# A change to a kernel

A Trainium2 kernel in raw Bass. Each change is traced through the code before it is run; then its result is given, and at the end why.

## The inputs

From the reference program:

~~~python
D_MODEL = 1024
BATCH = 1
SEQ = 512
DEPTH = 1
D_MIX = D_MODEL
ATTN_HEADS = 8
HEAD_DIM = 64
D_ATTN = ATTN_HEADS * HEAD_DIM
CONV_GROUPS = 8
D_CONV = D_MIX - D_ATTN
CONV_WIDTH = 3
IDX_HEADS = 8
IDX_DIM = 64
MAX_TOPK = 256
Q_BLOCK = 128
PEER_HEADS = 8
PEER_KEYS = 128
PEER_EXPERTS = PEER_KEYS * PEER_KEYS
PEER_HALF = 128
PEER_QDIM = 2 * PEER_HALF
PEER_TOPK = 16
EPS = 1e-6
SPLITS = [D_ATTN, D_ATTN, D_ATTN, D_CONV, D_CONV, D_CONV, IDX_HEADS * IDX_DIM, IDX_DIM, IDX_HEADS]
D_IN = sum(SPLITS)
CHUNK = 64
A_HEADS = 8
A_HEAD_DIM = 64
A_WIDTH = A_HEADS * A_HEAD_DIM
A_LEFT_CHUNKS = 8
A_BAND = (A_LEFT_CHUNKS + 1) * CHUNK
A_REL_CLIP = 256
A_N_REL = (CHUNK - 1) + A_REL_CLIP + 1
B_HEADS = 4
B_HEAD_DIM = 128
B_WIDTH = B_HEADS * B_HEAD_DIM
B_CONV = 4
C_WINDOWS = (2, 4, 8, 16)
C_GROUPS = 4
C_GROUP_DIM = 128
C_WIDTH = C_GROUPS * C_GROUP_DIM
N_BRANCH = 3
D_IN_2 = 3 * A_WIDTH + 4 * B_WIDTH + 2 * B_HEADS + C_WIDTH + N_BRANCH * D_MODEL
MOE_GROUPS = 4
def setup_inputs(seed=0):
    out = dict(first_inputs(seed))
    for name, value in second_inputs(seed + 1).items():
        if name != "x":
            out[name + "_2"] = value
    for name, value in third_inputs(seed + 2).items():
        if name != "x":
            out[name + "_3"] = value
    return out
def setup_inputs(seed=0):
    import zlib
    import numpy as np
    out = dict(_drawn_inputs(seed))
    spreads = {}
    factors = {'q_norm_w': 4.012,
     'k_norm_w': 4.426,
     'conv_b': 3.709,
     'gdn_dt_bias_2': 5.288,
     'norm_gain_3': 8.0,
     'w_in_3': 5.509,
     'b_forget_3': 8.0,
     'fox_qk_gain_3': 8.0,
     'moba_qk_gain_3': 8.0,
     'swa_qk_gain_3': 8.0,
     'sinks_3': 64.0,
     'w_out_3': 5.464,
     'rel_bias_3': 8.0}
    for name, (base, spread) in spreads.items():
        noise = np.random.default_rng([zlib.crc32(name.encode()), seed]).standard_normal(out[name].shape)
        drawn = base * np.exp(spread * noise) if base else spread * noise
        out[name] = __import__('jax').numpy.asarray(drawn.astype(out[name].dtype))
    for name, factor in factors.items():
        out[name] = (out[name] * factor).astype(out[name].dtype)
    return out
~~~

## The kernel

This version passes the check below. Parts that the changes do not touch are left out, as marked.

~~~python
import math
from contextlib import ExitStack
import numpy as np
import concourse.bass as bass
from concourse import mybir
ALU = mybir.AluOpType
ACT = mybir.ActivationFunctionType
AX = mybir.AxisListType.X
F32 = mybir.dt.float32
U32 = mybir.dt.uint32
I32 = mybir.dt.int32
F32R = mybir.dt.float32r
P = 128
L = 512
NT = L // P
D = 1024
# ... lines 17 to 20 left out
BANK = 512
class Stage:
# ... lines 23 to 32 left out
    def ps(self, name, shape=(P, BANK)):
# ... lines 34 to 43 left out
class Chain:
    def __init__(self, eng, sem):
        self.eng, self.sem, self.n = eng, sem, 0
    def step(self, ins):
        self.n += 1
        ins.then_inc(self.sem, 1)
    def join(self):
        if self.n:
            self.eng.wait_ge(self.sem, self.n)
    def __call__(self, ins):
        self.step(ins)
        self.join()
def tile(t):
    return slice(t * P, (t + 1) * P)
# ... lines 58 to 66 left out
def store_all(nc, tag, pairs):
    with Stage(nc, tag) as st:
        stored = st.sem("stored")
        with nc.Block(no_gpsimd_drain=True) as block:
            @block.sync
            def _(sp):
                for dst, src in pairs:
                    sp.dma_start(dst, src).then_inc(stored, 16)
                sp.wait_ge(stored, 16 * len(pairs))
# ... lines 76 to 84 left out
PH, PK, PT = 8, 128, 16
TAKEN = -3e38
def retrieval(nc, A, C, arena, h2, h2T, out, x, gate):
    E, R, G, FEW = PH * PT, 10, NT * PH, 4
    N = G * PT
    KB, NQ, AHEAD = 1024, 2 * PH, 10
    pqT, skT = arena.at(16 * KB, "pqT", [P, NQ, L]), arena.at(48 * KB, "skT", [P, NQ, PK])
    s = arena.at(56 * KB, "s", [P, 2, NQ, PK])
    gate_row = arena.at(16 * KB, "gate_row", [P, D])
    w_raw = arena.at(64 * KB, "w_raw", [P, 2, KD, P])
    woven = {0: (10,), 1: (11,), 2: (12,), 3: (13,), 4: (14, 15)}
    scores_after = {1: 5, 3: 6, 4: 7}
    with Stage(nc, "peer") as st:
        experts = st.sb("experts", [P, 2, PT], U32)
        weights = st.sb("weights", [P, 2, PT])
        v = st.sb("v", [P, 2, PT])
        ix = st.sb("ix", [P, 2, PT], U32)
        ixf = st.sb("ixf", [P, 2, PT])
        combo = st.sb("combo", [P, PT * PT])
        ts = st.sb("ts", [P, 2, PT])
        pos = st.sb("pos", [P, PT], U32)
        part = st.sb("part", [P, 2, PT], U32)
        partf = st.sb("partf", [P, 2, PT])
        pick = st.sb("pick", [P, 2, PT, PT])
        ef = st.sb("ef", [P, 2, PT])
        shift = st.sb("shift", [P, 2, PT])
        z = st.sb("z", [P, 1])
        uv = st.sb("uv", [P, R, 2, D])
        act_in = st.sb("act_in", [P, 2, PT])
# ... lines 114 to 119 stand in the diff
        chosen = st.sem("experts_chosen")
        uv_in = [st.sem(f"uv_in{i}") for i in range(R)]
        dotted, gelued, softened, weighed = st.sem("dotted"), st.sem("gelued"), st.sem("softened"), st.sem("weighed")
        diagonal, added, stored, gate_in = st.sem("diagonal"), st.sem("added"), st.sem("stored"), st.sem("gate_in")
        def place(n):
            return n // E, n % E
        def of_head(n):
            return n // PT % 2, n % PT
        with nc.Block(no_gpsimd_drain=True) as block:
            @block.sync
            def _(sp):
                for m in range(NQ):
                    if m >= 2:
                        sp.wait_ge(multiplied, m - 1)
                    sp.dma_start(w_raw[:, m % 2], A["peer_wq"][:, tile(m)].rearrange("(k p) n -> p k n", p=P))\
                        .then_inc(w_in[m % 2], 16)
                    if m == 1:
                        sp.dma_start(skT[:, :, :], A["subkeys_T"]).then_inc(sk_in, 16)
                sp.wait_ge(scored, PH + 4 * (NT - 1))
                sp.dma_start(gate_row[:, :], gate.broadcast_to([P, D])).then_inc(gate_in, 16)
            @block.gpsimd
            def _(pool):
                for g in range(G):
                    pool.wait_ge(chosen, g + 1)
                    for n in range(g * PT, (g + 1) * PT):
                        side, i = of_head(n)
                        if n >= R:
                            pool.wait_ge(added, n - R + 1)
                        pool.indirect_dma_start(uv[:, n % R, :, :].rearrange("p a d -> p (a d)"), None, A["peer_uv"],
                                                bass.IndirectOffsetOnAxis(ap=experts[:, side, i:i + 1], axis=0))\
                            .then_inc(uv_in[n % R], 16)
            @block.tensor
            def _(pe):
                def product(m, k):
                    if k == 0:
# ... lines 155 to 161 stand in the diff
                def first_scores(h):
# ... lines 163 to 189 stand in the diff
                    if m >= 2 and m % 2 == 0:
                        first_scores(m // 2 - 1)
                first_scores(AHEAD // 2 - 1)
                for h in range(PH):
# ... lines 194 to 200 stand in the diff
                        first_scores(scores_after[h])
# ... lines 202 to 211 stand in the diff
            def _(act):
                def scores(t):
                    if t >= 2:
# ... lines 215 to 221 stand in the diff
                    nc.scalar.activation(shift[:, g % 2, :], shift[:, g % 2, :], ACT.Exp).then_inc(exped, 1)
                def gelu(q):
                    side, i = of_head(q * FEW)
                    act.wait_ge(dotted, (q + 1) * FEW)
                    nc.scalar.activation(act_in[:, side, i:i + FEW], act_in[:, side, i:i + FEW], ACT.Gelu_apprx_tanh)\
                      .then_inc(gelued, 1)
                def diagonals(q):
                    act.wait_ge(weighed, q + 1)
                    for n in range(q * FEW, (q + 1) * FEW):
                        side, i = of_head(n)
                        if n >= 4:
                            act.wait_ge(added, n - 3)
                        nc.scalar.activation(diag[:, n % 4, :], C["ident"], ACT.Copy, scale=weights[:, side, i:i + 1])\
# ... lines 235 to 244 stand in the diff
                    if m >= 3 and m % 2 == 1:
                        first_scores(m // 2 - 1)
                    if m == 4:
                        exponentials(0)
                first_scores(AHEAD // 2 - 1)
                for g in range(G):
                    t, h = divmod(g, PH)
                    for i in range(PT // FEW):
                        q = g * (PT // FEW) + i
                        gelu(q)
                        diagonals(q)
                        if i == 2 and g + 1 < G:
                            exponentials(g + 1)
                        if i == 2 and g < PH:
                            for m in woven.get(g, ()):
                                query_moved(m)
                    if g < PH and g in scores_after:
                        first_scores(scores_after[g])
                    if g == 5:
                        scores(1)
                    if h == 5 and 1 <= t < NT - 1:
                        scores(t + 1)
            @block.vector
            def _(dve):
                chain = Chain(dve, done)
                def top16(rows):
                    for a in range(2):
                        for src, values, indices in rows:
                            chain.step(nc.vector.max(values[:, 8 * a:8 * a + 8], src))
                            yield
                        chain.join()
                        for src, values, indices in rows:
                            chain.step(nc.vector.max_index(indices[:, 8 * a:8 * a + 8], values[:, 8 * a:8 * a + 8], src))
                            yield
                        chain.join()
                        if a == 0:
                            for src, values, indices in rows:
                                chain.step(nc.vector.match_replace(src, values[:, 0:8], src, TAKEN))
                                yield
                            chain.join()
                def keys(g):
                    t, h = divmod(g, PH)
                    dve.wait_ge(moved, PH + 4 * (t - 1) + h // 2 + 1 if t else h + 1)
                    yield from top16([(s[:, t % 2, 2 * h + a, :], v[:, a, :], ix[:, a, :]) for a in range(2)])
                    chain.step(nc.vector.tensor_copy(ixf[:, :, :], ix[:, :, :]))
                    nc.vector.tensor_tensor(combo[:, :].rearrange("p (i j) -> p i j", i=PT),
                                            v[:, 0, :].unsqueeze(2).broadcast_to([P, PT, PT]),
                                            v[:, 1, :].unsqueeze(1).broadcast_to([P, PT, PT]),
# ... lines 293 to 301 left out
                    for a in range(2):
                        chain.step(nc.vector.tensor_tensor(
                            pick[:, a], partf[:, a, :].unsqueeze(2).broadcast_to([P, PT, PT]),
                            C["iota16"].unsqueeze(1).broadcast_to([P, PT, PT]), ALU.is_equal))
                        yield
                    chain.join()
                    for a in range(2):
                        chain.step(nc.vector.tensor_tensor(
                            pick[:, a], pick[:, a], ixf[:, a, :].unsqueeze(1).broadcast_to([P, PT, PT]), ALU.mult))
                        yield
                    chain.join()
                    chain(nc.vector.reduce_sum(ef[:, :, :], pick[:, :, :, :], AX))
                    yield
                    chain(nc.vector.scalar_tensor_tensor(ef[:, 0], ef[:, 0], float(PK), ef[:, 1], ALU.mult, ALU.add))
# ... lines 316 to 329 left out
                    dve.wait_ge(softened, g + 1)
                def weigh(q):
                    side, i = of_head(q * FEW)
                    few = slice(i, i + FEW)
                    dve.wait_ge(gelued, q + 1)
                    nc.vector.tensor_tensor(weights[:, side, few], weights[:, side, few], act_in[:, side, few],
                                            ALU.mult).then_inc(weighed, 1)
                def dot(n):
                    t, m = place(n)
                    side, i = of_head(n)
                    dve.wait_ge(uv_in[n % R], 16 * (n // R + 1))
                    nc.vector.tensor_tensor_reduce(uv[:, n % R, 0, :], uv[:, n % R, 0, :], h2[:, t, :], 1.0, 0.0,
                                                   ALU.mult, ALU.add, act_in[:, side, i:i + 1]).then_inc(dotted, 1)
# ... lines 343 to 350 stand in the diff
                    chain(nc.vector.tensor_tensor(x[:, t, :], x[:, t, :], out[:, t, :], ALU.add))
                    yield
                def finish(steps):
                    for _ in steps:
                        pass
                finish(keys(0))
                for g in range(G):
                    t, h = divmod(g, PH)
                    coming = keys(g + 1) if g + 1 < G else iter(())
                    for i in range(PT):
                        n = g * PT + i
# ... lines 362 to 386 stand in the diff
    with Stage(nc, "firsts") as st:
        arena = Arena(nc, st, 175 * KB)
        c_col, eps, iw = st.sb("c_col", [P, KD]), st.sb("eps", [P, 1]), st.sb("iw", [P, NT, HEADS])
        cw, cb, cgain, again = st.sb("cw", [P, 4, 3]), st.sb("cb", [P, 4]), st.sb("cgain", [P, 4]), st.sb("again", [P, 4])
        qk_gain, best = st.sb("qk_gain", [P, 2]), st.sb("best", [P, NT, 8])
        sums, halves, roots = st.sb("sums", [P, NT]), st.sb("halves", [P, 2, NT]), st.sb("roots", [P, NT])
        n_works = NT * HEADS
        top, total, yrs = st.sb("top", [P, n_works]), st.sb("total", [P, n_works]), st.sb("yrs", [P, 2, P])
        hn, iqT, ikT = arena.at(0, "hn", [P, NT, D]), arena.at(0, "iqT", [P, 4, L]), arena.at(8 * KB, "ikT", [P, L])
        rel, rsq, iwT = arena.at(10 * KB, "rel", [P, 2, L]), arena.at(14 * KB, "rsq", [P, L]), arena.at(14 * KB, "iwT", [P, L])
        h2 = arena.at(0, "h2", [P, NT, D])
        mod = arena.at(16 * KB, "mod", [P, 4, D])
# ... lines 399 to 402 left out
        ada_first = arena.at(72 * KB, "ada_first", [P, 8, 4, BANK])
        qkT, v_tm, sel = (arena.at(72 * KB, "qkT", [P, 8, L]), arena.at(88 * KB, "v_tm", [P, NT, DA]),
                          arena.at(96 * KB, "sel", [P, NT, L]))
        h2T = arena.at(72 * KB, "h2T", [P, KD, L])
# ... lines 407 to 411 left out
        acc_first, acc_last = arena.at(152 * KB + 128, "acc_first", [P, 2, BANK]), arena.at(0, "acc_last", [P, 2, BANK])
        ada_raw, tsq = arena.at(164 * KB + 128, "ada_raw", [P, 2, BANK]), arena.at(168 * KB + 128, "tsq", [P, 4, P])
        norm_row = arena.at(170 * KB + 128, "norm_row", [P, D])
        w1_at = {2: 136, 3: 144, 0: 152, 1: 160}
        w1 = {kp: (arena.at(a * KB, f"w1_high{kp}", [P, 2, BANK], F32R), arena.at((a + 4) * KB, f"w1_low{kp}", [P, 2, BANK], F32R))
# ... lines 417 to 420 left out
        closing = [dict(src=A["w_out"][2 * P * kp:2 * P * kp + 2 * P, BANK * half:BANK * half + BANK], kb=2, w=BANK,
# ... lines 422 to 445 left out
        big, mid, spare, side = ([st.ps(f"{n}{i}") for i in range(2)] for n in ("acc", "mid", "spare", "side"))
        all_banks = (*big, *mid, *spare, *side)
        half0_banks, half1_banks = (*side, *big), (*mid, *spare)
# ... lines 449 to 468 left out
        COLS = [2 * BANK, 3 * BANK, 0, BANK] + [BANK * i for i in (4, 5, 8, 9, 6, 7, 10, 11)]
# ... lines 470 to 482 left out
        def column(j, n=1):
            return slice(COLS[j], COLS[j] + BANK)
        def mod_row(j):
            half = slice(BANK * (j % 2), BANK * (j % 2) + BANK)
            if j < 4:
                return mod1[:, 1 - j // 2, half]
            return mod[:, ROW[COLS[j] // BANK], half]
# ... lines 490 to 522 left out
        def ada_tensor(pe):
            yield -200.0
            pe.wait_ge(c_ready, 1)
            for j in range(4):
                if j >= 2:
                    pe.wait_ge(ada_out, j - 1)
                for k in range(KD):
                    if k % 4 == 0:
                        pe.wait_ge(ada1_in[2 * j + k // 4], 16)
                    mm = nc.tensor.matmul(side[j % 2][:, :], c_col[:, k:k + 1].broadcast_to([P, P]),
                                          ada_first[:, 2 * j + k // 4, k % 4, :], start=(k == 0), stop=(k == KD - 1))
                mm.then_inc(ada_done, 1)
            for j in range(4, N_ADA):
# ... lines 536 to 542 left out
                nc.tensor.matmul(side[j % 2][:, :], C["ones"], ada_acc(j), start=True, stop=True).then_inc(ada_done, 1)
        def ada_vector(dve):
# ... lines 545 to 547 left out
            for j in range(N_ADA):
# ... lines 549 to 569 left out
                dst, bank = mod_row(j), side[j % 2][:, :]
                if j < 2 or j in (6, 7):
# ... lines 572 to 574 left out
                    nc.vector.tensor_tensor(dst, dst, norm_row[:, BANK * (j % 2):BANK * (j % 2) + BANK], ALU.mult)\
# ... lines 576 to 588 left out
        def turned_part(t, half):
            return (slice(None), slice(4 * half, 4 * half + 4), tile(t))
# ... lines 591 to 677 left out
        def products(pe):
            for p, piece in enumerate(pieces[:HALF1]):
# ... lines 680 to 710 left out
                rows = slice(0, piece["w"])
                for k in range(KD):
                    if k == 4:
                        yield (starts[p] + ends[p]) / 2
                    for r, (a, b) in enumerate(three_products((hT[0][:, k, :], hT[1][:, k, :]), (wh[:, k, :], wl[:, k, :]))):
                        mm = nc.tensor.matmul(bank[rows, :], b, a, start=(k == 0 and r == 0), stop=(k == KD - 1 and r == 2))
# ... lines 717 to 841 left out
        def half_of(h):
            return slice(HD * (h % 2), HD * (h % 2) + HD)
# ... lines 844 to 861 left out
        def rel_vector(dve):
# ... lines 863 to 881 left out
            chain.join()
            for r in range(TOPK // 8):
# ... lines 884 to 886 left out
                chain.join()
# ... lines 888 to 891 left out
                chain.join()
# ... lines 893 to 896 left out
            chain.join()
# ... lines 898 to 912 left out
        turned, moved, mixed, scaled = (st.sem(n) for n in ("turned", "turned_moved", "mixed", "scaled"))
        soft_chain = st.sem("soft_chain")
        def soft_tensor(pe):
# ... lines 916 to 918 left out
            for key, what, n in sorted(later):
# ... lines 920 to 933 left out
                else:
                    pe.wait_ge(moved, n + 1)
# ... lines 936 to 940 left out
        def soft_scalar(act):
# ... lines 942 to 944 left out
            for key, what, n in sorted(later):
# ... lines 946 to 951 left out
                else:
                    act.wait_ge(turned, n + 1)
                    nc.scalar.activation(probs[:, n % 2, 0:keys], mid[n % 2][:, 0:keys], ACT.Copy).then_inc(moved, 1)
# ... lines 955 to 993 left out
        def spare_bank(*job):
            if job == ("sums", "k"):
                return side[1]
# ... lines 997 to 1016 left out
        def spare_tensor(pe):
            later = [(key, 0, job, i) for key, job, i in jobs if job != "sums"]
            later += [(done_key(*group_of_norm[b]) + 2.0, 1, "square", b) for b in range(8)]
            for key, _, what, i in sorted(later):
# ... lines 1021 to 1051 left out
                elif what == "spread":
                    pe.wait_ge(inverted, i // 4 + 1)
                    rows32 = slice(32 * (i % 4), 32 * (i % 4) + 32)
# ... lines 1055 to 1156 left out
        def closed_vector(dve):
# ... lines 1158 to 1162 left out
            for key, what, t in sorted(later):
                yield key
                if what < 2:
                    n = NT * what + t
                    part = slice(BANK * what, BANK * what + BANK)
# ... lines 1168 to 1185 left out
                else:
                    dve.wait_ge(h2_turned, t + 1)
                    nc.vector.tensor_copy(h2T[turned_part(NT - 1, 1)], four(half0_banks[t % 4])).then_inc(h2_last, 1)
        def closed_scalar(act):
# ... lines 1190 to 1195 left out
            for key, what, t in sorted(later):
                yield key
                if what < 2:
# ... lines 1199 to 1202 left out
                    nc.scalar.activation(tsq[:, :, :].rearrange("p b q -> p (b q)"), x[:, t, BANK * what:BANK * what + BANK],
# ... lines 1204 to 1208 left out
                else:
# ... lines 1210 to 1212 left out
                    nc.scalar.activation(h2T[turned_part(t, half)], four(half0_banks[n % 4]), ACT.Copy).then_inc(h2_moved, 1)
# ... lines 1214 to 1242 left out
        return arena.base, h2, h2T
def first_block(nc, A, C, x):
    KB = 1024
    with Stage(nc, "first") as blk:
        gate2 = nc.dram_tensor("gate2_row", (1, D), F32, kind="Internal").ap()
        base, h2, h2T = first_mixer(nc, A, C, x, gate2)
        clear_spent_semaphores(nc)
        with Stage(nc, "ffn") as ffn:
# ... lines 1251 to 1253 left out
            retrieval(nc, A, C, arena, h2, h2T, out, x, gate2)
CH = 64
A_CLIP = 256
BH, BD = 4, 128
# ... lines 1258 to 1334 left out
def mixers(nc, A, C, x):
    W = A["w_in_2"]
    KB = 1024
    with Stage(nc, "mixers") as st:
# ... lines 1339 to 1342 left out
        lin, rows, cw = st.sb("lin", [P, NT, 2 * BH]), st.sb("rows", [P, 2 * BH]), st.sb("cw", [P, 12, 4])
# ... lines 1344 to 1395 left out
        plan = [([dict(src=W[:, COL["beta"]:COL["beta"] + 2 * BH], kb=KD, w=2 * BH, X=xT, groups=[("ab", 0)])], 0.0),
# ... lines 1397 to 1403 left out
                ([dict(src=A["w_out_2"][2 * P * kp:2 * P * kp + 2 * P, BANK * half:BANK * half + BANK], kb=2, w=BANK, X=yT_parts,
# ... lines 1405 to 1425 left out
        big = [st.ps(f"acc{i}") for i in range(2)]
# ... lines 1427 to 1480 left out
        def products(pe):
            ready = {"o2": (pooled_low, 4), "o0": (band_low, 4), "o1": (delta_low, BH)}
            for p, piece in enumerate(pieces):
# ... lines 1484 to 1490 left out
                for i, (name, m) in enumerate(piece["groups"]):
# ... lines 1492 to 1519 left out
                    else:
                        at_col = slice(P * i, P * i + P)
# ... lines 1522 to 1636 left out
        def rows_closed(dve):
            for n in range(2 * NT):
# ... lines 1639 to 1642 left out
                part = x[:, t, BANK * half:BANK * half + BANK]
# ... lines 1644 to 1650 left out
        def small_loads(sp):
            yield -90.0
            sp.dma_start(cw[:, :, :], A["gdn_conv_col"]).then_inc(small_in, 16)
            sp.dma_start(rows[:, 0:BH], A["a_log"].broadcast_to([P, BH])).then_inc(small_in, 16)
            sp.dma_start(rows[:, BH:], A["dt_bias"].broadcast_to([P, BH])).then_inc(small_in, 16)
# ... lines 1656 to 1677 left out
        def pool_vector(dve):
# ... lines 1679 to 1682 left out
            for i in range(4):
# ... lines 1684 to 1687 left out
                chain.join()
# ... lines 1689 to 1723 left out
        turned, moved, mixed, scaled = st.sem("turned"), st.sem("turned_moved"), st.sem("mixed"), st.sem("scaled")
# ... lines 1725 to 1731 left out
        def band_tensor(pe):
# ... lines 1733 to 1745 left out
            for key, what, n in sorted(later):
                h, t = works[n]
                half, keys = slice(64 * (h % 2), 64 * (h % 2) + 64), keys_of(n)
# ... lines 1749 to 1762 left out
                else:
                    pe.wait_ge(moved, n + 1)
# ... lines 1765 to 1776 left out
        def band_scalar(act):
# ... lines 1778 to 1786 left out
            for key, what, n in sorted(later):
# ... lines 1788 to 1793 left out
                else:
# ... lines 1795 to 1797 left out
                    nc.scalar.activation(probsT[:, n % 2, 0:keys], mid[n % 2][:, 0:keys], ACT.Copy).then_inc(moved, 1)
# ... lines 1799 to 1844 left out
        def decay_vector(dve):
# ... lines 1846 to 1850 left out
            nc.vector.tensor_tensor(a, a, rows[:, BH:].unsqueeze(1).broadcast_to([P, NT, BH]), ALU.add).then_inc(for_act, 1)
# ... lines 1852 to 1870 left out
            nc.vector.scalar_tensor_tensor(g[:, :, :], a, -1.0, rows[:, 0:BH].unsqueeze(1).broadcast_to([P, NT, BH]),
# ... lines 1872 to 1874 left out
            for c in range(2):
                half = slice(CH * c, CH * c + CH)
# ... lines 1877 to 1881 left out
        def decay_scalar(act):
# ... lines 1883 to 1886 left out
            nc.scalar.activation(rows[:, 0:BH], rows[:, 0:BH], ACT.Exp).then_inc(from_act, 1)
# ... lines 1888 to 1925 left out
        def conv_vector(dve):
# ... lines 1927 to 1933 left out
            for key, what, i in sorted(later):
                yield key
                if what == 0:
# ... lines 1937 to 1941 left out
                    chain.join()
# ... lines 1943 to 1999 left out
        def delta_tensor(pe, s):
            d, heads = stream_sems[s], range(SH * s, SH * s + SH)
            one, two = own[s]
            def cols(h, part=0):
                return slice(SW * part + P * (h - SH * s), SW * part + P * (h - SH * s) + P)
            for t in range(NT):
# ... lines 2006 to 2056 left out
                for c in range(2):
                    half, toks = slice(CH * c, CH * c + CH), slice(4 + P * t + CH * c, 4 + P * t + CH * c + CH)
# ... lines 2059 to 2082 left out
        def delta_scalar(act, s):
            d, hs = stream_sems[s], slice(SH * s, SH * s + SH)
# ... lines 2085 to 2087 left out
            for t in range(NT):
# ... lines 2089 to 2109 left out
                for c in range(2):
                    half = slice(CH * c, CH * c + CH)
# ... lines 2112 to 2126 left out
        def delta_vector(dve, s):
            d, heads, hs = stream_sems[s], range(SH * s, SH * s + SH), slice(SH * s, SH * s + SH)
# ... lines 2129 to 2132 left out
            def cols(h, part=0):
                return slice(SW * part + P * (h - SH * s), SW * part + P * (h - SH * s) + P)
# ... lines 2135 to 2138 left out
            for t in range(NT):
# ... lines 2140 to 2142 left out
                for h in heads:
                    ins = nc.vector.tensor_scalar(dec[:, h, :], one[:, cols(h)], gc[:, t, h:h + 1], 0.0,
                                                  ALU.subtract, ALU.max)
                    if h == SH * s + SH - 1:
                        chain.join()
# ... lines 2148 to 2158 left out
                chain.join()
# ... lines 2160 to 2166 left out
                chain.join()
# ... lines 2168 to 2178 left out
                chain.join()
                for h in heads:
                    chain.step(nc.vector.tensor_scalar(k_tm[:, h, :], k_tm[:, h, :], kdf[:, t, h:h + 1], None, ALU.mult))
                for j in range(LV):
                    yield hop(s, t, 12 + 4 * j)
                    dve.wait_ge(d["pe"], base + 5 + 2 * j)
                    chain.join()
# ... lines 2186 to 2200 left out
                for c in range(2):
                    half = slice(CH * c, CH * c + CH)
                    yield hop(s, t, 32 + 4 * c)
                    dve.wait_ge(d["pe"], base + 15 + 2 * c)
                    if c == 0 and t == 0:
                        chain.join()
# ... lines 2207 to 2211 left out
                    for h in heads:
                        ins = nc.vector.scalar_tensor_tensor(S[:, h, :], S[:, h, :], egl[:, t, c, h:h + 1],
                                                             two[:, cols(h)], ALU.mult, ALU.add)
                        if h == SH * s + SH - 1:
                            chain.join()
# ... lines 2217 to 2267 left out
def routing(nc, A, C, x, st, f, rows):
    NL = GROUPS + NE
    raw, xg, ob, banks, wts, over, rows_in, rows_out, w_slot = (f[n] for n in ("raw", "xg", "ob", "banks", "wts", "over", "rows_in",
# ... lines 2271 to 2273 left out
    w_raw, w_high, w_low = st.sb("w_raw", [P, KD, NL]), st.sb("rw_high", [P, KD, NL], F32R), st.sb("rw_low", [P, KD, NL], F32R)
# ... lines 2275 to 2279 left out
    hits, before, pos, count = (st.sb(n, s) for n, s in (("hits", [P, NT, NE]), ("before", [P, NT, NE]), ("pos", [P, NT, NE]),
                                                         ("count", [P, NE])))
# ... lines 2282 to 2292 left out
    def turned_part(t, half):
        return (slice(None), slice(4 * half, 4 * half + 4), tile(t))
    def four(bank):
        return bank[:, :].rearrange("p (k t) -> p k t", k=4)
    def rows_vector(dve):
        chain = Chain(dve, ln_chain)
# ... lines 2299 to 2303 left out
        for i, (what, t) in enumerate(order):
# ... lines 2305 to 2316 left out
            else:
# ... lines 2318 to 2320 left out
                nc.vector.tensor_tensor(xT[1][turned_part(t, half)], four(banks[n]),
                                        xT[0][turned_part(t, half)].bitcast(F32), ALU.subtract).then_inc(x_low, 1)
    def rows_scalar(act):
# ... lines 2324 to 2326 left out
        for i, (what, t) in enumerate(order):
# ... lines 2328 to 2343 left out
            else:
# ... lines 2345 to 2347 left out
                nc.scalar.activation(xT[0][turned_part(t, half)], four(banks[n]), ACT.Copy).then_inc(x_high, 1)
    def rows_tensor(pe):
        for n in range(2 * NT):
# ... lines 2351 to 2353 left out
            for b in range(4):
                tr = nc.tensor.transpose(banks[n][:, tile(b)], x[:, t, tile(4 * half + b)], C["ident"])
            tr.then_inc(turned, 1)
    def router_scalar(act):
        yield 9.5
        act.wait_ge(router_loaded, 32)
        nc.scalar.activation(w_high[:, :, :], w_raw[:, :, :], ACT.Copy).then_inc(w_rounded, 1)
# ... lines 2361 to 2364 left out
        nc.scalar.activation(lgT[0:NL, :], banks[0][0:NL, :], ACT.Copy).then_inc(copied, 1)
# ... lines 2366 to 2369 left out
    def router_tensor(pe):
# ... lines 2371 to 2373 left out
        for k in range(KD):
            for r, (a, b) in enumerate(three_products((xT[0][:, k, :], xT[1][:, k, :]), (w_high[:, k, :], w_low[:, k, :]))):
                mm = nc.tensor.matmul(banks[0][0:NL, :], b, a, start=(k == 0 and r == 0), stop=(k == KD - 1 and r == 2))
        mm.then_inc(routed, 1)
        pe.wait_ge(copied, 1)
        for t in range(NT):
            tr = nc.tensor.transpose(banks[1][:, NL * t:NL * t + NL], lgT[0:NL, tile(t)], C["ident"][0:NL, 0:NL])
        tr.then_inc(lg_turned, 1)
        pe.wait_ge(hits_ready, 1)
        nc.tensor.matmul(banks[3][:, 0:P], C["ones"], C["all_cum"], start=True, stop=True)
        flat = hits[:, :, :].rearrange("p t e -> p (t e)")
        nc.tensor.matmul(banks[2][:, 0:NT * NE], C["all_cum"], flat, start=True, stop=True)
        nc.tensor.matmul(banks[2][:, NT * NE:2 * NT * NE], C["ones"], flat, start=True, stop=True).then_inc(cum_done, 1)
        pe.wait_ge(at_ready, 1)
        for c in range(2 * NT):
            mm = nc.tensor.matmul(banks[4][:, 0:4 * NE], at_slot[:, c, :], filled[:, c, :], start=(c == 0), stop=(c == 2 * NT - 1))
        mm.then_inc(slots_made, 1)
    def router_vector(dve):
        chain = Chain(dve, chain_sem)
# ... lines 2393 to 2399 left out
        nc.vector.tensor_tensor(w_low[:, :, :], w_raw[:, :, :], w_high[:, :, :].bitcast(F32), ALU.subtract).then_inc(w_rest, 1)
        yield 40.0
        dve.wait_ge(lg_turned, 1)
        chain(nc.vector.tensor_tensor(lg[:, :, :], banks[1][:, 0:NT * NL].rearrange("p (t n) -> p t n", t=NT),
# ... lines 2404 to 2407 left out
        chain.join()
# ... lines 2409 to 2412 left out
        chain.join()
# ... lines 2414 to 2420 left out
        chain.join()
# ... lines 2422 to 2425 left out
        chain.join()
# ... lines 2427 to 2441 left out
        chain.join()
# ... lines 2443 to 2447 left out
        within = banks[2][:, 0:NT * NE].rearrange("p (t e) -> p t e", t=NT)
        in_tile = banks[2][:, NT * NE:2 * NT * NE].rearrange("p (t e) -> p t e", t=NT)
# ... lines 2450 to 2457 left out
        nc.vector.tensor_tensor(at_slot, banks[3][:, 0:P].unsqueeze(1).broadcast_to([P, 2 * NT, P]),
# ... lines 2459 to 2470 left out
        of_slot = banks[4][:, 0:4 * NE].rearrange("p (f e) -> p f e", f=4)
# ... lines 2472 to 2479 left out
    with nc.Block(no_gpsimd_drain=True) as block:
        @block.sync
        def _(sp):
            sp.dma_start(ob[:, 0, :], A["ln1_g"].broadcast_to([P, D])).then_inc(rows_loaded, 16)
            sp.dma_start(ob[:, 1, :], A["ln1_b"].broadcast_to([P, D])).then_inc(rows_loaded, 16)
            sp.dma_start(w_raw[:, :, :], A["router_w"].rearrange("(k p) n -> p k n", p=P)).then_inc(router_loaded, 16)
# ... lines 2486 to 2491 left out
            for i, n in enumerate(("ln2_g", "ln2_b", "norm_gain_3")):
                sp.dma_start(rows[:, i, :], A[n].broadcast_to([P, D])).then_inc(last_loaded, 16)
# ... lines 2494 to 2513 left out
def slotted_experts(nc, A, C, x, wts, over, rows):
    FB, HP, RAW, RING, XG = FF // P, KD // 2, 6, 3, 4
    x_rows = nc.dram_tensor("x_rows", (L, D), F32, kind="Internal").ap()
    results = nc.dram_tensor("results", (2 * L, D), F32, kind="Internal").ap()
# ... lines 2518 to 2735 left out
def expert_layers(nc, A, C, x, wts, over, results):
    FB, DC = FF // P, D // BANK
    with Stage(nc, "experts") as st:
# ... lines 2739 to 2750 left out
        down_done, added, _ = st.sem("down_done"), st.sem("added"), None
        ND = NT * DC
        banks = (*up[0], *up[1], *down)
        with nc.Block(no_gpsimd_drain=True) as block:
            @block.vector
            def _(dve):
                with dve.If(dve.value_load(over[0:1, 0:1], min_val=0, max_val=1) > 0):
                    nc.vector.memset(y[:, :, :], 0.0).then_inc(y_clear, 1)
                    dve.wait_ge(y_clear, 1)
                    with dve.Fori(0, NE // 2) as i:
                        for b in range(2):
# ... lines 2762 to 2765 left out
                            for n in range(ND):
# ... lines 2767 to 2769 left out
                                nc.vector.scalar_tensor_tensor(ys, down[n % 4][:, :], wts[:, t, bass.ds(2 * i + b, 1)], ys,
                                                               ALU.mult, ALU.add).then_inc(added, 1)
                    dve.wait_ge(added, NE * ND)
# ... lines 2773 to 2801 left out
            def _(act):
                with act.If(act.value_load(over[0:1, 0:1], min_val=0, max_val=1) > 0):
                    for k in range(KD):
                        act.wait_ge(x_turned, k + 1)
                        nc.scalar.activation(xT[:, k, :], banks[k][:, :], ACT.Copy).then_inc(x_moved, 1)
# ... lines 2807 to 2812 left out
            def _(pe):
                with pe.If(pe.value_load(over[0:1, 0:1], min_val=0, max_val=1) > 0):
                    def expert(e, b, first):
# ... lines 2816 to 2828 left out
                        for n in range(ND):
                            t, j = divmod(n, DC)
                            if n >= 4 or not (first and b == 0):
                                pe.wait_ge(added, (2 * e + b) * ND + n - 3)
# ... lines 2833 to 2847 left out
def second_block(nc, A, C, x):
    mixers(nc, A, C, x)
    rows = last_rows(nc)
# ... lines 2851 to 2885 left out
def third_block(nc, A, C, x, out, results, rows):
    W = A["w_in_3"]
    KB = 1024
    with Stage(nc, "third") as st:
# ... lines 2890 to 2943 left out
        big, mid, spare, sb_bank = ([st.ps(f"{n}{i}") for i in range(2)] for n in ("acc", "mid", "spare", "stick"))
# ... lines 2945 to 2947 left out
        part_used, out_done, closed, stored = st.sem("part_used"), st.sem("out_done"), st.sem("closed"), st.sem("stored")
# ... lines 2949 to 3447 left out
        turned, moved, mixed, scaled, sunk = (st.sem(n) for n in ("turned", "turned_moved", "mixed", "scaled", "sunk"))
# ... lines 3449 to 3453 left out
        def soft_tensor(pe):
# ... lines 3455 to 3457 left out
            for key, what, n in sorted(later):
# ... lines 3459 to 3470 left out
                else:
                    pe.wait_ge(moved, n + 1)
# ... lines 3473 to 3477 left out
        def soft_scalar(act):
# ... lines 3479 to 3481 left out
            for key, what, n in sorted(later):
# ... lines 3483 to 3490 left out
                else:
                    act.wait_ge(turned, n + 1)
                    nc.scalar.activation(probs[:, n % 2, 0:keys], mid[n % 2][:, 0:keys], ACT.Copy).then_inc(moved, 1)
# ... lines 3494 to 3520 left out
        sb_masked, sb_turned, sb_moved, sb_mixed, sb_stored = (st.sem("sb_" + n) for n in ("masked", "turned", "moved",
# ... lines 3522 to 3608 left out
        def rows_out(sp_queue):
            for n in range(2 * NT):
# ... lines 3611 to 3613 left out
                sp_queue.dma_start(out[tile(t), BANK * half:BANK * half + BANK], x[:, t, BANK * half:BANK * half + BANK])\
                  .then_inc(stored, 16)
        with nc.Block(no_gpsimd_drain=True) as block:
            @block.sync
            def _(sp_queue):
                weave(weights_in(sp_queue), loads(sp_queue), rows_out(sp_queue))
                sp_queue.wait_ge(stored, 16 * 2 * NT)
# ... lines 3621 to 3671 left out
def program(nc, A, out, blocks=(1, 2, 3)):
    Stage.spent.clear()
    with Stage(nc, "all") as top:
# ... lines 3675 to 3680 left out
        if 2 in blocks:
            results, rows = second_block(nc, A, C, x)
# ... lines 3683 to 3702 left out
~~~

## The check

Each version is built for the chip and then run in the instruction-level simulator with its race detector on. The run must end, and the outputs must be finite and agree with the reference within bounds. A version can fail by a data race, a semaphore race, a deadlock, NaN or inf, wrong values, a read of memory that it has not written, or a refusal by the build. The simulator fills memory that was never written with NaN and refuses most reads of bytes that still belong to an earlier tile.

## Change 1, to the kernel above

~~~diff
--- before.py
+++ after.py
@@ -114,6 +114,7 @@
         diag = st.sb("diag", [P, 4, P])
         banks = [st.ps(f"s{i}") for i in range(4)]
         acc = [[st.ps(f"acc{i}{j}") for j in range(2)] for i in range(2)]
+        upper, lower = slice(64, P), slice(0, 64)
         w_in, sk_in, multiplied, q_moved = [st.sem(f"wq_in{i}") for i in range(2)], st.sem("sk_in"), st.sem("multiplied"), st.sem("q_moved")
         scored, moved = st.sem("scored"), st.sem("scores_moved")
         shifted, exped, used, done = st.sem("shifted"), st.sem("exponentials"), st.sem("scores_used"), st.sem("chain")
@@ -155,7 +156,7 @@
                         pe.wait_ge(w_in[m % 2], 16 * (m // 2 + 1))
                         if m >= 2:
                             pe.wait_ge(q_moved, m - 1)
-                    mm = nc.tensor.matmul(acc[1][m % 2][:, :], w_raw[:, m % 2, k, :], h2T[:, k, :], start=(k == 0),
+                    mm = nc.tensor.matmul(banks[2 + m % 2][:, :], w_raw[:, m % 2, k, :], h2T[:, k, :], start=(k == 0),
                                           stop=(k == KD - 1))
                     if k == KD - 1:
                         mm.then_inc(multiplied, 1)
@@ -163,27 +164,34 @@
                     pe.wait_ge(q_moved, 2 * h + 2)
                     if h == 0:
                         pe.wait_ge(sk_in, 16)
-                    if h >= 4:
-                        pe.wait_ge(moved, h - 3)
+                    if h >= 2:
+                        pe.wait_ge(moved, h - 1)
                     for j in range(2):
-                        mm = nc.tensor.matmul(banks[h % 4][:, tile(j)], pqT[:, 2 * h + j, tile(0)], skT[:, 2 * h + j, :],
+                        mm = nc.tensor.matmul(banks[h % 2][:, tile(j)], pqT[:, 2 * h + j, tile(0)], skT[:, 2 * h + j, :],
                                               start=True, stop=True)
                     mm.then_inc(scored, 1)
                 def later_scores(t):
                     for b in range(4):
-                        pe.wait_ge(moved, b + 5 if t == 1 else PH + 4 * (t - 2) + b + 1)
+                        pe.wait_ge(moved, PH + 4 * (t - 1) + b - 1)
                         for j in range(4):
-                            mm = nc.tensor.matmul(banks[b][:, tile(j)], pqT[:, 4 * b + j, tile(t)],
+                            mm = nc.tensor.matmul(banks[b % 2][:, tile(j)], pqT[:, 4 * b + j, tile(t)],
                                                   skT[:, 4 * b + j, :], start=True, stop=True)
                         mm.then_inc(scored, 1)
-                def add_row(n):
+                def add_pair(n):
                     t, m = place(n)
-                    pe.wait_ge(diagonal, n + 1)
-                    pe.wait_ge(uv_in[n % R], 16 * (n // R + 1))
+                    if m == 0 and t:
+                        pe.wait_ge(stored, 2 * t)
+                    pe.wait_ge(diagonal, n + 2)
+                    for i in range(2):
+                        pe.wait_ge(uv_in[(n + i) % R], 16 * ((n + i) // R + 1))
                     for j in range(2):
-                        mm = nc.tensor.matmul(acc[t % 2][j][:, :], diag[:, n % 4, :], uv[:, n % R, 1, j * BANK:(j + 1) * BANK],
-                                              start=(m == 0), stop=(m == E - 1))
-                    mm.then_inc(added, 1)
+                        side = slice(j * BANK, (j + 1) * BANK)
+                        for rows, other in ((lower, upper), (upper, lower)):
+                            nc.tensor.matmul(acc[0][j][rows, :], diag[rows, n % 4, rows], uv[rows, n % R, 1, side],
+                                             start=(m == 0), stop=(m == E - 2))
+                            mm = nc.tensor.matmul(acc[1][j][other, :], diag[rows, (n + 1) % 4, rows], uv[rows, (n + 1) % R, 1, side],
+                                                  start=(m == 0), stop=(m == E - 2))
+                    mm.then_inc(added, 2)
                 for m in range(AHEAD):
                     for k in range(KD):
                         product(m, k)
@@ -194,7 +202,8 @@
                     steps = [(m, k) for m in woven.get(h, ()) for k in range(KD)]
                     per = len(steps) // KD
                     for i in range(PT):
-                        add_row(h * PT + i)
+                        if i % 2 == 0:
+                            add_pair(h * PT + i)
                         for step in steps[i * per:(i + 1) * per]:
                             product(*step)
                     if h in scores_after:
@@ -202,10 +211,9 @@
                     if h == 5:
                         later_scores(1)
                 for t in range(1, NT):
-                    if t >= 2:
-                        pe.wait_ge(stored, 2 * (t - 1))
                     for n in range(t * E, (t + 1) * E):
-                        add_row(n)
+                        if n % 2 == 0:
+                            add_pair(n)
                         if n == t * E + E // 2 and t + 1 < NT:
                             later_scores(t + 1)
             @block.scalar
@@ -215,7 +223,7 @@
                         act.wait_ge(used, PH * (t - 1))
                     for b in range(4):
                         act.wait_ge(scored, PH + 4 * (t - 1) + b + 1)
-                        nc.scalar.activation(s[:, t % 2, 4 * b:4 * b + 4, :], banks[b][:, :]
+                        nc.scalar.activation(s[:, t % 2, 4 * b:4 * b + 4, :], banks[b % 2][:, :]
                                              .rearrange("p (j k) -> p j k", j=4), ACT.Copy).then_inc(moved, 1)
                 def exponentials(g):
                     act.wait_ge(shifted, g + 1)
@@ -235,10 +243,10 @@
                           .then_inc(diagonal, 1)
                 def query_moved(m):
                     act.wait_ge(multiplied, m + 1)
-                    nc.scalar.activation(pqT[:, m, :], acc[1][m % 2][:, :], ACT.Copy).then_inc(q_moved, 1)
+                    nc.scalar.activation(pqT[:, m, :], banks[2 + m % 2][:, :], ACT.Copy).then_inc(q_moved, 1)
                 def first_scores(h):
                     act.wait_ge(scored, h + 1)
-                    nc.scalar.activation(s[:, 0, 2 * h:2 * h + 2, :], banks[h % 4][:, 0:2 * PK].rearrange("p (j k) -> p j k", j=2),
+                    nc.scalar.activation(s[:, 0, 2 * h:2 * h + 2, :], banks[h % 2][:, 0:2 * PK].rearrange("p (j k) -> p j k", j=2),
                                          ACT.Copy).then_inc(moved, 1)
                 for m in range(AHEAD):
                     query_moved(m)
@@ -343,8 +351,13 @@
                 def collect(t):
                     dve.wait_ge(added, (t + 1) * E)
                     for j in range(2):
-                        nc.vector.tensor_copy(out[:, t, j * BANK:(j + 1) * BANK], acc[t % 2][j][:, :])\
-                          .then_inc(stored, 1)
+                        side = slice(j * BANK, (j + 1) * BANK)
+                        for rows, other in ((lower, upper), (upper, lower)):
+                            chain.step(nc.vector.tensor_copy(out[rows, t, side], acc[1][j][other, :]))
+                    chain.join()
+                    for j in range(2):
+                        side = slice(j * BANK, (j + 1) * BANK)
+                        nc.vector.tensor_tensor(out[:, t, side], out[:, t, side], acc[0][j][:, :], ALU.add).then_inc(stored, 1)
                 def opened(t):
                     chain(nc.vector.tensor_tensor(out[:, t, :], out[:, t, :], gate_row[:, :], ALU.mult))
                     yield
@@ -362,25 +375,22 @@
                         dot(n)
                         if i == 1:
                             softmax(g)
+                        if h == 0 and t and i == 6:
+                            collect(t - 1)
                         if n >= FEW and i % FEW == 0:
                             weigh(n // FEW - 1)
                         for _ in range(3):
                             next(coming, None)
                     finish(coming)
-                    if h == 2 and t:
-                        collect(t - 1)
                     if t == NT - 1 and 3 <= h < 3 + NT - 1:
                         if h == 3:
                             dve.wait_ge(gate_in, 16)
                             dve.wait_ge(stored, 2 * (NT - 1))
                         finish(opened(h - 3))
                 weigh(N // FEW - 1)
-                dve.wait_ge(added, N)
-                for j in range(2):
-                    side = slice(j * BANK, (j + 1) * BANK)
-                    chain.step(nc.vector.tensor_tensor(out[:, NT - 1, side], acc[(NT - 1) % 2][j][:, :], gate_row[:, side], ALU.mult))
-                chain.join()
-                chain(nc.vector.tensor_tensor(x[:, NT - 1, :], x[:, NT - 1, :], out[:, NT - 1, :], ALU.add))
+                collect(NT - 1)
+                dve.wait_ge(stored, 2 * NT)
+                finish(opened(NT - 1))
 def first_mixer(nc, A, C, x, gate2):
     W = A["w_in"]
     KB = 1024
~~~

### Trace

1. The diff in order.
   - New slices `upper` (64 to 127) and `lower` (0 to 63).
   - `product` writes `banks[2 + m % 2]` instead of `acc[1][m % 2]`; `query_moved` reads the same bank.
   - `first_scores` uses `banks[h % 2]`, with `moved >= h - 1` from h = 2.
   - `later_scores` uses `banks[b % 2]`, with `moved >= PH + 4 * (t - 1) + b - 1`; the scalar `scores` reads `banks[b % 2]`.
   - `add_row` becomes `add_pair`: eight 64 by 64 matmuls into `acc[0][j]` and `acc[1][j]`, a `stored >= 2 * t` wait, and `added` raised by 2.
   - The tile loop calls it for even n and drops the old `stored` wait.
   - `collect` copies `acc[1]` with halves exchanged, then adds `acc[0]`; it moves to h == 0, i == 6. The tail calls `collect(NT - 1)` and `opened(NT - 1)`.

2. PSUM space. There are four `banks` and four `acc`, eight in all, unchanged. Products hold banks 2 and 3, scores hold 0 and 1, accumulators the rest. For m = 2, the wait `q_moved >= 1` covers the earlier contents of bank 2. This closes.

3. Do different row tiles write one bank and quadrant? With `rows = lower`, row tile 0 writes `acc[0][j]` partitions 0 to 63 and `acc[1][j]` partitions 64 to 127. With `rows = upper`, row tile 64 writes `acc[0][j]` 64 to 127 and `acc[1][j]` 0 to 63. Each bank and quadrant therefore sees only one row tile. The Trainium skill (PSUM) measures the collision between row tiles within one bank × quadrant; the same page quotes AWS more strictly, per bank, so a remnant of doubt stays there. `start` at m == 0 clears only the written quadrants, so the two halves do not clear each other. `stop` at m = 126 is reached by even m.

4. Do the values add up? Odd row n+1 lands for output partitions `other` out of source partitions `rows`. `collect` copies `acc[1][j][other]` to `out[rows]`, undoing the exchange, and then adds `acc[0][j]`. Each element gets even plus odd rows. The final add has one PSUM input, and `chain.join()` precedes it. Values close.

5. `added` by 2. Pair 0 gives 2, pair 2 gives 4, pair 126 gives 128. The gather for n = 10 waits for 1 and is met by pair 0, which has read slot 0. The diagonal for n = 4 waits for 1 and n = 5 for 2, both met after pair 0. `collect(0)` waits for 128. No wait can pass before its slot is read. The skill overview says compute semaphores step by 1, yet the printed lines do not show the builder refusing a 2.

6. Can `collect` and `stored` block each other? Pair 128 waits for `stored >= 2`. `collect(0)` runs in group 8 at i = 6 and waits for `added >= 128`. The last pair of tile 0 needs diagonals to 127, hence `weigh(31)`, issued in group 8 at i = 0. `dot(134)` needs gather 134, which needs `added >= 125`. Both are available without pair 128. This closes.

7. `first_scores`, h = 2: `moved >= 1` means the h = 0 copy from bank 0 is finished. For h = 7, `moved >= 6` covers h = 5 in bank 1. These close.

8. `later_scores(1)`, by the numbers. The waits for b = 0 to 3 are 7, 8, 9, 10. The first tile gives eight `moved` increments, so b = 0 and b = 1 pass. For b = 2 the ninth is needed, from `scores(1)` with b = 0 on ACT. PE issues `later_scores(1)` after h == 5, when all pairs to 94 are issued, giving `added` 96. ACT reaches `if g == 5: scores(1)` after group 5, whose last diagonals (n = 95) need only `added >= 92`. ACT then sees `scored >= 9`, copies, and frees bank 0. No cycle in this tile.

9. `later_scores(2)`, by the numbers. PE calls it inside `for n in range(t * E, (t + 1) * E)` when `n == t * E + E // 2`, with E = 128 and t = 1, so after `add_pair(192)`. At that point `added` can reach 194 at most. The waits are 11, 12, 13, 14. Increments possible before `scores(2)` are 8 + 4 = 12, so b = 0 and b = 1 issue. The b = 2 wait asks for 13, which only `scores(2)` with b = 0 supplies.

10. Where does ACT issue `scores(2)`? The line is `if h == 5 and 1 <= t < NT - 1: scores(t + 1)`, at the end of group 13, the unit holding rows 208 to 223. Row 192 is the first of group 12. Question: can ACT get through groups 12 and 13 while PE stands at b = 2? `diagonals` waits `added >= n - 3`. For n = 196 that is 193, for n = 197 it is 194, both met. For n = 198 it is 195. PE would deliver 196 only with `add_pair(194)`, which stands behind `later_scores(2)` on the same queue.

11. Does another supplier exist? `moved` is raised only in `first_scores` (eight) and `scores` (four a tile); `query_moved` raises `q_moved`. ACT cannot jump ahead, as the Trainium skill (PSUM) calls its queue strict FIFO, and the matmuls stay in program order. The old wait, `PH + 4 * (t - 2) + b + 1`, gave 9 to 12 for t = 2 and was satisfied by the preceding tile alone, because four banks held all four blocks. With two banks the third block needs the copies of the same tile, and PE issues them more than a group before ACT does. So PE waits for `moved` 13, ACT waits for `added` 195, and neither moves.

12. Remaining: `opened(NT - 1)` follows `stored >= 2 * NT`, and `gate_in` was waited for at h == 3. Nothing new there.

13. Weighing. The row-tile question in step 3 is a matter of possible rules; the cycle in steps 9 to 11 follows from fixed counts on every schedule and occurs in tile 1, midway. The forecast is a hang, with PE at `moved >= 13` and ACT at `added >= 195`.

Verdict before the run: it deadlocks (chance of passing: 3 in 100).

### Result

The version deadlocked.

~~~text
DeadlockException: Deadlock detected!
simulate(): machine quiescent with 52 timeline(s) still parked — deadlock:
  core 0 I-11681: parked on SemWait { wait: SyncWait { sync_type: semaphore, id: 116, ant_name: Some("peer_uv_in4"), wait_mode: sem_ge_imm, wait_value: Some(336), wait_reg: None }, receive_overhead_ns: 7 }
  core 0 I-3700: parked on SemWait { wait: SyncWait { sync_type: semaphore, id: 105, ant_name: Some("peer_scored"), wait_mode: sem_ge_imm, wait_value: Some(20), wait_reg: None }, receive_overhead_ns: 0 }
  core 0 I-4524: parked on SemWait { wait: SyncWait { sync_type: semaphore, id: 127, ant_name: Some("peer_added"), wait_mode: sem_ge_imm, wait_value: Some(195), wait_reg: None }, receive_overhead_ns: 8 }
[cut]
~~~

## Trying a fix

Steps 9 to 11 found this. `peer_added` 195 is step 10's count, also gather 204's; `peer_uv_in4` 336 is `dot(204)`; `peer_scored` 20 is sync's gate wait. The cut message omits PE's 13. Repair: PE must issue group 13's rows before scoring, as tile 0 does.

~~~diff
--- before.py
+++ after.py
@@ -215,5 +215,5 @@
                         if n % 2 == 0:
                             add_pair(n)
-                        if n == t * E + E // 2 and t + 1 < NT:
+                        if n == t * E + 6 * PT - 1 and t + 1 < NT:
                             later_scores(t + 1)
             @block.scalar
~~~

PE now scores after `add_pair(222)`, so `added` reaches 224 and the last diagonal of group 13 needs only 220. ACT reaches `scores(2)` and supplies `moved` 13 and 14. `keys(16)` needs 13 only in group 15; tile 2 repeats this at row 351. Gate loading follows the last scores, before its wait at h == 3. The remaining risk is a race or wrong value in the half-array sums that the hang hid. Chance of passing: 82 in 100.

The patched version passed the check.

The run confirms that scoring after `add_pair(222)` ends the cycle, as scoring after `add_pair(350)` does for `later_scores(3)`; it was not run on a chip. This is a cure that keeps the two score banks. It gives up the early issue of blocks 0 and 1 after `add_pair(192)`. "PE must issue group 13's rows before scoring" is too strong: ACT calling `scores(t + 1)` between the diagonals for n = 195 and n = 196 would also supply the copies. `used`, which `scores` waits for first, is raised on lines left out.

## Why change 1 failed

A wait on an in-order queue may count only events that need nothing queued behind it. Four banks protected the old call after `add_row(192)`: its waits were met by the preceding tile's copies alone. The cycle lies in waits and queue order, so a chip would hang too (not run).

The trace in hindsight. The forecast was right, and steps 9 to 11 decided it: their counts hold against the printed lines. Left out of the trace: Pool's gather 204 waits for the same `added` count as the diagonal for n = 198, and tile 2 would meet the same pattern at `later_scores(3)`. Step 3's doubt over two row tiles in different quadrants of one bank stays open for the chip; the patched version keeps those matmuls. Its pass bears out the exchanged halves and the increment of 2 in the simulator.

To carry over. When a change leaves fewer buffers for the same blocks, check whether a wait now needs an event that it did not need before, and whether the engine that raises the event can reach it without work queued behind that wait.
